# A change to a kernel

A Trainium2 kernel in Tile. Each change is traced through the code before it is run; then its result is given, and at the end why.

## The inputs

From the reference program:

~~~python
D_MODEL = 1024
BATCH = 1
SEQ = 1024
DEPTH = 1
GRID_W = 64
N_MEM = 256
HEAD_DIM = 64
NA_HEADS = 6
NA_WIDTH = NA_HEADS * HEAD_DIM
NA_WIN_ROWS = 8
NA_WIN_COLS = 16
RW_HEADS = 6
RW_WIDTH = RW_HEADS * HEAD_DIM
DECAY_LORA = 64
AAA_LORA = 64
GATE_LORA = 128
MEM_HEADS = 4
MEM_WIDTH = MEM_HEADS * HEAD_DIM
N_BRANCH = 3
N_EXPERTS = 16
EC_CAPACITY = 2
EXPERT_FF = 2 * D_MODEL
RMS_EPS = 1e-6
GN_EPS = 64e-5
IN_WIDTHS = (NA_WIDTH, NA_WIDTH, NA_WIDTH, RW_WIDTH, RW_WIDTH, RW_WIDTH, DECAY_LORA, AAA_LORA, GATE_LORA, MEM_WIDTH, D_MODEL, D_MODEL, D_MODEL)
D_IN = sum(IN_WIDTHS)
kernel_name = 'hybrid_na_rwkv7_mem_ecmoe_encoder'
~~~

The reference program's inputs, by name, type and shape:

~~~text
x: float32 [1, 1024, 1024]
mem: float32 [1, 256, 1024]
norm_mix_g: float32 [1, 1024]
norm_mem_g: float32 [1, 1024]
w_in: float32 [1, 1024, 5888]
na_rpb: float32 [1, 6, 15, 31]
rw_mu_rkv: float32 [1, 2, 3, 384]
rw_mu_w: float32 [1, 2, 64]
rw_mu_a: float32 [1, 2, 64]
rw_w0: float32 [1, 2, 384]
rw_w2: float32 [1, 2, 64, 384]
rw_a0: float32 [1, 2, 384]
rw_a2: float32 [1, 2, 64, 384]
rw_k_k: float32 [1, 384]
rw_k_a: float32 [1, 384]
rw_r_k: float32 [1, 6, 64]
rw_g2: float32 [1, 128, 384]
rw_ln_g: float32 [1, 384]
rw_ln_b: float32 [1, 384]
w_mem_kv: float32 [1, 1024, 512]
w_branch_na: float32 [1, 384, 1024]
w_branch_rw: float32 [1, 384, 1024]
w_branch_mem: float32 [1, 256, 1024]
w_out: float32 [1, 1024, 1024]
norm_ffn_g: float32 [1, 1024]
w_router: float32 [1, 1024, 16]
w_exp_gate: float32 [1, 16, 1024, 2048]
w_exp_up: float32 [1, 16, 1024, 2048]
w_exp_down: float32 [1, 16, 2048, 1024]
norm_final_g: float32 [1024]
~~~

## The kernel

This version passes the check below. Parts that the changes do not touch are left out, as marked.

~~~python
import math
from contextlib import ExitStack
import numpy as np
import concourse.bass as bass
import concourse.tile as tile
from concourse import mybir
from concourse._compat import with_exitstack
import concourse._compat as _compat
def _warn_once_fixed(msg, *args, **kwargs):
    kwargs.pop("level", None)
_compat.warn_once_per_call_stack = _warn_once_fixed
_compat.log.warn_once_per_call_stack = _warn_once_fixed
# ... lines 13 to 15 left out
except Exception:
    pass
# ... lines 18 to 22 left out
OP = mybir.AluOpType
AX = mybir.AxisListType
PSUM = bass.MemoryType.PSUM
DRAM = bass.MemoryType.DRAM
S = 1024
D = 1024
NM = 256
NE = 16
CAP = 128
FF = 2048
KD = 8
NCH = 2
NT = NCH * 64
NSTEP = S // NT
NB = 12 * NCH
CEXP = math.exp(-0.5)
NEG = -1.0e30
RAWB, SPLB = 14, 4
DGE = 8192
LAG = (9, 9, 9, 3, 3, 3, 2, 2, 1)
WOS = (3, 4, 5, 6)
NRV = 5
# ... lines 45 to 51 stand in the diff
NFILL, PER_ROW, TROW, PFB, RES, PRE, ROW0 = 35, 7.0, 8, 2, 24, 26, 10
def shape_constants():
    p = np.arange(128)
    f = np.arange(128)
    ph, fh = p // 64, f // 64
    pt, ft = p % 64, f % 64
    same = ph[:, None] == fh[None, :]
    c = {}
    c["ident"] = (p[:, None] == f[None, :])
    c["cent"] = (p[:, None] == f[None, :]) - same / 64.0
    c["ones128"] = same
    t = np.arange(64)
    strict = t[None, :] > pt[:, None]
    incl = t[None, :] >= pt[:, None]
    c["mscore"] = np.concatenate([strict, incl], 1)
    own = ph[:, None, None] == np.arange(2)[None, :, None]
    c["ownin"] = (own & incl[:, None]).reshape(128, 128)
    c["hsel"] = ph[:, None] == np.arange(2)[None, :]
# ... lines 70 to 76 left out
    for k_, v in c.items():
# ... lines 78 to 80 left out
        cols.append(v)
# ... lines 82 to 87 left out
def lay(inputs):
    a = {k: np.asarray(v) for k, v in inputs.items()}
# ... lines 90 to 102 left out
    o["rpb"] = np.stack([np.concatenate([window_bias(a["na_rpb"][0], rh, ct) for ct in range(3)], 3) for rh in range(2)], 1)
# ... lines 104 to 112 left out
    o["par"] = np.ascontiguousarray(np.concatenate([v for _, v in par], 1))
# ... lines 114 to 121 left out
    return {k: np.ascontiguousarray(v) for k, v in o.items()}
NROW, NCOL, COL0S, CTYPE = 12, (24, 32, 24), (0, 8, 24, 40), (0, 1, 1, 2)
BOFF = [0, 288, 672, 960]
WSUM = sum(NCOL[t] for t in CTYPE)
def window_bias(rpb, rh, ct):
    cg = (0, 1, 3)[ct]
    r, c = 8 * rh + np.arange(8), 16 * cg + np.arange(16)
    kr, kc = 4 * rh + np.arange(NROW), COL0S[cg] + np.arange(NCOL[ct])
# ... lines 130 to 139 left out
def block_kernel(ctx: ExitStack, tc: tile.TileContext, T, out, dbg=None, upto=99):
    nc = tc.nc
    dbg = dbg or {}
    V, A, G, PE, SP = nc.vector, nc.scalar, nc.gpsimd, nc.tensor, nc.sync
    LO, UP = slice(0, 64), slice(64, 128)
    dram = ctx.enter_context(tc.tile_pool(name="dram", bufs=1, space=DRAM))
    def scratch(name, shape):
        if name in dbg:
            return dbg[name]
        t = dram.tile(list(shape), F32, name=name)
# ... lines 150 to 157 left out
    ident = C("ident")
    mhalf = cp.tile([128, 16], F32, name="mhalf")
    V.memset(mhalf, -0.5)
    def row_b(name, pool):
        t = pool.tile([128, D], F32, name="grow")
        src = T[name]
        A.dma_start(t, bass.AP(tensor=src.tensor, offset=src.offset, ap=[[0, 128], [1, D]]))
# ... lines 165 to 168 left out
    pna = scratch("pna", (6, 128, S))
    pvc = scratch("pvc", (3, 128, 16 * WSUM))
    pmq = scratch("pmq", (2, 128, S))
    pgt = scratch("pgt", (24, 128, S))
    pkv = scratch("pkv", (4, 128, NM))
# ... lines 174 to 177 left out
    def rinv_of(ss, dst, n, inv_n, eps):
        t = cp.tile([128, 16], F32, name="rinv_t", bufs=2)
        V.tensor_scalar(t[:, :n], ss, inv_n, eps, op0=OP.mult, op1=OP.add)
        G.tensor_tensor(dst, t[:, :n], mhalf[:, :n], op=OP.pow)
    def newton(y, x, t):
        V.tensor_scalar(y.bitcast(I32), x.bitcast(I32), 1, None, op0=OP.logical_shift_right)
        V.tensor_scalar(y.bitcast(I32), y.bitcast(I32), -1, 0x5f3759df, op0=OP.mult, op1=OP.add)
        for _ in range(3):
            V.tensor_mul(t, y, y)
            V.scalar_tensor_tensor(t, t, -0.5, x, op0=OP.mult, op1=OP.mult)
            V.scalar_tensor_tensor(y, t, 1.5, y, op0=OP.add, op1=OP.mult)
    def split(pool, raw, shape, name, bufs, eng=None):
        hi = pool.tile(shape, F32R, name=name + "h", bufs=bufs)
        lo = pool.tile(shape, F32R, name=name + "l", bufs=bufs)
        split_to(hi, lo, raw, eng)
        return hi, lo
    def split_to(hi, lo, src, eng=None):
        if eng:
            eng.tensor_copy(hi, src)
        else:
            A.activation(hi, src, AF.Copy)
        V.tensor_sub(lo, src, hi.bitcast(F32))
    def mm3(out_, k_, K, lh, ll, rh, rl):
        PE.matmul(out_, lh, rh, start=(k_ == 0), stop=False)
        PE.matmul(out_, ll, rh, start=False, stop=False)
        PE.matmul(out_, lh, rl, start=False, stop=(k_ == K - 1))
# ... lines 204 to 206 left out
    nq = nqx.enter_context(tc.tile_pool(name="nq", bufs=1))
    kt0 = [nq.tile([128, S], F32R, name=f"KT{v}") for v in "hl"]
# ... lines 209 to 212 left out
    def norm_T(pool, tps, src, ntile, grow, hi, lo):
        for i in range(ntile):
            with tc.high_priority(PRI):
                xt = pool.tile([128, D], F32, name="xt", bufs=XTB)
                SP.dma_start(xt, src[i * 128:(i + 1) * 128, :])
            sq = pool.tile([128, D], F32, name="sq", bufs=1)
            ss = pool.tile([128, 2], F32, name="ss", bufs=2)
            A.activation(sq, xt, AF.Square, accum_out=ss[:, 0:1])
            rinv_of(ss[:, 0:1], ss[:, 1:2], 1, 1.0 / D, 1e-6)
            h = pool.tile([128, D], F32, name="h", bufs=2)
            V.scalar_tensor_tensor(h, xt, ss[:, 1:2], grow, op0=OP.mult, op1=OP.mult)
            for b in range(2):
                p = tps.tile([128, 512], F32, name="tr", bufs=5)
                for k in range(4):
                    PE.transpose(p[:, k * 128:(k + 1) * 128], h[:, (4 * b + k) * 128:(4 * b + k + 1) * 128], ident)
                split_to(hi[:, 4 * b:4 * b + 4, i * 128:(i + 1) * 128], lo[:, 4 * b:4 * b + 4, i * 128:(i + 1) * 128],
                         p.rearrange("p (k t) -> p k t", k=4))
    def project(rawp, w, j0, j1, rh, rl, n, func, scale, dst):
        for j in range(j0, j1):
# ... lines 232 to 235 left out
            for s0 in range(0, n, 512):
                m = min(512, n)
                p = pbank()
                for k in range(KD):
                    mm3(p[:, :m], k, KD, wh[:, k], wl[:, k], rh[:, k, s0:s0 + m], rl[:, k, s0:s0 + m])
                with tc.high_priority():
                    po = pp.tile([128, 512], F32, name="po", bufs=2)
                    A.activation(po[:, :m], p[:, :m], func, scale=scale)
                SP.dma_start(dst[j - j0][:, s0:s0 + m], po[:, :m])
    hhi = pp.tile([128, KD, S], F32R, name="hhi")
    hlo = pp.tile([128, KD, S], F32R, name="hlo")
    with tc.tile_pool(name="wp", bufs=1, side="right", reuse_waits="tile") as wp:
        with (tc.tile_pool(name="np", bufs=1, side="right", reuse_waits="tile") as npool,
              tc.tile_pool(name="tps", bufs=1, space=PSUM, reuse_waits="tile") as tps):
            mhi = npool.tile([128, KD, NM], F32R, name="mhi")
            mlo = npool.tile([128, KD, NM], F32R, name="mlo")
# ... lines 252 to 260 left out
            project(wp, T["wkv"], 0, 4, mhi, mlo, NM, AF.Copy, 1.0, pkv)
        with (tc.tile_pool(name="qp", bufs=1, side="right", reuse_waits="tile") as qp,
              tc.tile_pool(name="qps", bufs=1, space=PSUM, reuse_waits="tile") as qps):
            hw0 = qp.tile([128, 12], F32, name="hw0")
            V.tensor_scalar(hw0, par[:, _PAR["w0"][0]:_PAR["a0"][1]], 0.5, None, op0=OP.mult)
            hka = qp.tile([128, 6], F32, name="hka")
            kas = par[:, _PAR["ka"][0]:_PAR["ka"][1]]
            V.tensor_scalar(hka[:, 0:3], kas, 0.5, None, op0=OP.mult)
            V.tensor_scalar(hka[:, 3:6], kas, -0.5, 1.0, op0=OP.mult, op1=OP.add)
            omu = qp.tile([128, 18], F32, name="omu")
            V.tensor_scalar(omu, par[:, _PAR["mu"][0]:_PAR["mu"][1]], -1.0, 1.0, op0=OP.mult, op1=OP.add)
            omw = qp.tile([128, 2], F32, name="omw")
            V.tensor_scalar(omw, par[:, _PAR["muwa"][0]:_PAR["muwa"][1]], -1.0, 1.0, op0=OP.mult, op1=OP.add)
# ... lines 274 to 276 left out
            for j in range(3):
                V.tensor_scalar(bork[:, j], C("ones128"), P_("rk", j), None, op0=OP.mult)
# ... lines 279 to 285 left out
            def row(n, name, bufs):
# ... lines 287 to 291 left out
                G.memset(pf[:, 0:S + 2:S + 1], 0.0)
                for s0 in (0, 512):
                    p = pbank()
                    for k in range(KD):
                        mm3(p, k, KD, wh[:, k], wl[:, k], hhi[:, k, s0:s0 + 512], hlo[:, k, s0:s0 + 512])
                    with tc.high_priority():
                        A.activation(pf[:, 1 + s0:513 + s0], p, AF.Copy)
                return pf
            def mixed(d, pf, om, mu, name, bufs):
                cur, sh = (slice(1, S + 1), slice(0, S)) if d == 0 else (slice(S, 0, -1), slice(S + 1, 1, -1))
                m = qp.tile([128, S], F32, name=name, bufs=bufs)
                A.activation(m, pf[:, cur], AF.Copy, scale=om)
                V.scalar_tensor_tensor(m, pf[:, sh], mu, m, op0=OP.mult, op1=OP.add)
# ... lines 305 to 307 left out
            for d in range(2):
                m = mixed(d, pf, omw[:, d:d + 1], P_("muwa", d), f"ml{d}", 1)
                A.activation(m[LO], m[LO], AF.Tanh)
                ml.append(m)
# ... lines 312 to 319 left out
            for j in range(3):
# ... lines 321 to 333 left out
                for d in range(2):
# ... lines 335 to 341 left out
                    rb = qp.tile([128, 8, 2, 64], F32, name="rb", bufs=1)
                    A.activation(rb.rearrange("p i h c -> p (i h) c"),
                                 rn[:, 1, 16 * d:16 * d + 16, None].to_broadcast([128, 16, 64]), AF.Copy)
                    kn = qp.tile([128, S], F32, name="kn", bufs=1)
                    for b, hs in enumerate(halves):
                        z = qbank()
                        for i in range(4):
                            PE.transpose(z[:, i * 128:(i + 1) * 128], rb[:, 4 * b + i].rearrange("p h c -> p (h c)"), ident)
                        V.scalar_tensor_tensor(kn[:, hs], K[d][:, hs], P_("kk", j), z, op0=OP.mult, op1=OP.mult)
# ... lines 351 to 353 left out
                    A.activation(uu, t1, AF.Identity, scale=hka[:, j:j + 1], bias=hka[:, 3 + j:4 + j])
                    V.tensor_mul(uu, uu, K[d])
                    SP.dma_start(pz[d][6 + j], uu)
                    V.scalar_tensor_tensor(t1, t1, 1.0, kn, op0=OP.add, op1=OP.mult)
# ... lines 358 to 376 left out
        project(wp, T["wt"], 1, 2, hhi, hlo, S, AF.Copy, 1.0, plat)
# ... lines 378 to 380 left out
    rp = rctx.enter_context(tc.tile_pool(name="rp", bufs=1, side="right", reuse_waits="tile"))
    def big():
        return rps.tile([128, 3, 2, 2, 64], F32, name="sc", bufs=1)
    def one():
        return rps.tile([128, 3, 128], F32, name="tr", bufs=2)
# ... lines 386 to 389 left out
    V.tensor_scalar(nsel, C("hsel"), -1.0, None, op0=OP.mult)
    NU, ARB = 3, 3
    Tbd = []
    for i in range(NU):
        t = rp.tile([128, NCH, 3, 2, 64], F32, name=f"Tbd{i}")
        G.memset(t, 0.0)
        Tbd.append(t)
    lob = []
    for i in range(2):
        t = rp.tile([128, NCH, 3, 2, 64], F32, name=f"lob{i}")
        G.memset(t, 0.0)
        lob.append(t)
# ... lines 402 to 412 left out
    def load_unit(u):
# ... lines 414 to 417 left out
        pt = rp.tile([128, 12, NT], F32, name="pt", bufs=2)
        SP.dma_start(pt, pz[d][0:12, :, t0:t0 + NT].rearrange("j p t -> p j t"))
        XV = rp.tile([128, 3, NCH, 64], F32, name="XV", bufs=NU + 1)
        SP.dma_start(XV.rearrange("p j c t -> p j (c t)"), pz[d][12:15, :, t0:t0 + NT].rearrange("j p t -> p j t"))
        raw_in[u] = (ld, pt, XV)
    ch = lambda t: t.rearrange("p j (c t) -> p j c t", c=NCH)
    fl = lambda t: t.rearrange("p j c t -> p (j c) t")
    def prep(u):
        ld, pt, XV = raw_in.pop(u)
        if u + 1 < len(units):
            load_unit(u + 1)
        R, kk, uu, bb = (pt[:, 3 * i:3 * i + 3] for i in range(4))
        o = {}
        def st_E():
            o["E"] = E = rp.tile([128, 3, NCH, 65], F32, name="E", bufs=1)
            A.activation(E, ld, AF.Exp)
            A.activation(ld, ld, AF.Exp, scale=-1.0)
        def st_A():
# ... lines 436 to 439 left out
            for h in range(2):
                V.scalar_tensor_tensor(fl(AR[:, :, :, 1, h]), fl(ch(R)), C("hsel")[:, h:h + 1], fl(E[:, :, :, 1:65]), op0=OP.mult, op1=OP.mult)
        def st_B():
            E, AR = o["E"], o["AR"]
            for h in range(2):
                V.scalar_tensor_tensor(fl(AR[:, :, :, 0, h]), fl(ch(kk)), nsel[:, h:h + 1], fl(E[:, :, :, 0:64]), op0=OP.mult, op1=OP.mult)
        def st_X():
            o["XB"] = XB = rp.tile([128, 3, NCH, 2, 64], F32, name="XB", bufs=NU)
            for h, q in enumerate((LO, UP)):
                V.scalar_tensor_tensor(fl(XB[q, :, :, h]), fl(ch(bb)[q]), 0.5, fl(ld[q, :, :, 1:65]), op0=OP.mult, op1=OP.mult)
# ... lines 450 to 461 left out
        def st_o(c):
            sc, LT, AR = o["sc"], o["LT"], o["AR"]
            for h, q in enumerate((LO, UP)):
                V.tensor_mul(LT[q, c], sc[q, :, 0, h, :], ms[q, 0:1, :].to_broadcast([64, 3, 64]))
            LB = rp.tile([128, 3, 2, 64], F32, name="LB", bufs=2 * ARB)
            V.tensor_mul(LB, sc[:, :, 1], ownin[:, None].to_broadcast([128, 3, 2, 64]))
            for h, q in enumerate((UP, LO)):
                V.tensor_mul(AR[q, :, c, :, h, :], sc[q, :, :, h, :], ms[q, None].to_broadcast([64, 3, 2, 64]))
            o["LB"].append(LB)
# ... lines 471 to 481 left out
        steps = {"E": st_E, "A": st_A, "B": st_B, "X": st_X, "L": st_L, "T": st_T}
        for v in PSEQ.split():
            if v == "|":
                yield
            elif len(v) == 1:
# ... lines 487 to 489 left out
        yield
    def t_inverse(u):
# ... lines 492 to 494 left out
        G.tensor_copy(tt, eye32)
        for j in range(31):
            m, n = j // 4 + 1, 31 - j
            G.tensor_tensor(tm[:, 0:m, 0:n], tt[:, 0:m, j:j + 1].to_broadcast([4 * NB, m, n]),
                            lt[:, j, None, j + 1:32].to_broadcast([4 * NB, m, n]), op=OP.mult)
            G.tensor_tensor(tt[:, 0:m, j + 1:32], tt[:, 0:m, j + 1:32], tm[:, 0:m, 0:n], op=OP.add)
        for _ in range(TROW):
            yield
# ... lines 503 to 505 left out
        yield
# ... lines 507 to 510 left out
        yield
    def chain(u):
        d, s = units[u]
        (XB, XV), pc, AR, LT, LBs, _ = pre.pop(u)
# ... lines 515 to 520 left out
        def keys(c):
            pt = one()
            for j in range(3):
                PE.transpose(pt[:, j], XB[:, j, c].rearrange("p a t -> p (a t)"), ident)
            pv = one()
            for j in range(3):
                for h, q in enumerate((UP, LO)):
                    PE.matmul(pv[q, j, 0:64], XV[:, j, c], ident[:, 64 * h:64 * h + 64], start=True, stop=True)
            bk = rp.tile([128, 3, 128], F32, name="bk", bufs=2)
            A.activation(bk, pt, AF.Copy)
            g = gs[c]
            A.activation(g[UP, :, :, 0, :], pv[UP, :, None, 0:64].to_broadcast([64, 3, 2, 64]), AF.Copy)
            A.activation(g[LO, :, :, 1, :], pv[LO, :, None, 0:64].to_broadcast([64, 3, 2, 64]), AF.Copy)
            bks[c] = bk
        def decay(c):
            sp = rp.tile([128, 3, 64], F32, name="sp", bufs=2)
            for h, q in enumerate((LO, UP)):
                V.tensor_mul(sp[q], gs[c][q, :, 0, h, :], pc[q, :, c].to_broadcast([64, 3, 64]))
            return sp
        keys(0)
        for h in range(2):
            q = slice(64 * h, 64 * h + 32)
            A.activation(LoT[q, :, :, h, 32:64], LT[q, :, :, 32:64], AF.Copy)
        yield
        for c in range(NCH):
            g = gs[c]
            gn = newG()
            gs.append(gn)
            u0 = chb()
            for j in range(3):
                for h, q in enumerate((LO, UP)):
                    PE.matmul(u0[q, j], AR[:, j, c, 0, h, :], g[:, j, 0, h, :], start=True, stop=True)
            u0s = rp.tile([128, 3, 64], F32, name="u0s", bufs=2)
            A.activation(u0s, u0, AF.Copy)
            sp = decay(c)
            yield
# ... lines 557 to 561 left out
            A.activation(u1s, u1, AF.Copy)
            yield
# ... lines 564 to 567 left out
            A.activation(ws, w, AF.Copy)
            yield
# ... lines 570 to 572 left out
            A.activation(g[UP, :, 1, 1, :], u1[UP], AF.Copy)
            if c + 1 < NCH:
                keys(c + 1)
            yield
            sn = chb()
            for j in range(3):
                for h, q in enumerate((LO, UP)):
                    PE.matmul(sn[q, j], bks[c][:, j, 64 * h:64 * h + 64], g[:, j, 1, h, :], start=True, stop=True)
            for j in range(3):
                for h, q in enumerate((LO, UP)):
                    V.scalar_tensor_tensor(gn[q, j, 0, h, :], sn[q, j], pc[q, j, c], sp[q, j], op0=OP.mult, op1=OP.add)
            y = chb()
            for j in range(3):
                for h, q in enumerate((LO, UP)):
                    PE.matmul(y[q, j], g[:, j, 0, h, :], AR[:, j, c, 1, h, :], start=(j == 0), stop=False, skip_group_check=True)
            for j in range(3):
                for h, q in enumerate((LO, UP)):
                    PE.matmul(y[q, j], g[:, j, 1, h, :], LBs[c][:, j, h, :], start=False, stop=(j == 2), skip_group_check=True)
            if d == 0:
                dst = ysb[:, :, c * 64:c * 64 + 64]
            else:
                e = NT - 1 - c * 64
                dst = ysb[:, :, e:(e - 64 if e >= 64 else None):-1]
            A.activation(dst, y, AF.Copy)
            yield
        Gst[d] = gs[NCH]
        SP.dma_start(yrw[d][:, :, ta:ta + NT].rearrange("j p t -> p j t"), ysb)
# ... lines 600 to 606 stand in the diff
        raws, ops = {}, {}
        def load(n):
            if n < len(jobs):
                raws[n] = pp.tile([128, KD, 128], F32, name="wraw", bufs=1)
                SP.dma_start(raws[n], T["wt"][jobs[n][0]])
        def prepw(n):
            if n < len(jobs):
                ops[n] = split(pp, raws.pop(n), [128, KD, 128], "w", 2)
        pend = []
        def evac():
            while pend:
# ... lines 618 to 624 stand in the diff
                    for cg in range(4):
                        w = NCOL[CTYPE[cg]]
                        if cg % 2 == 0:
                            po, a0 = pp.tile([128, 512], F32, name="po", bufs=2), 0
                        A.activation(po[:, a0:a0 + 8 * w].rearrange("p (r c) -> p r c", c=w),
                                     p.rearrange("p (r c) -> p r c", c=64)[:, :, COL0S[cg]:COL0S[cg] + w], AF.Copy)
                        SP.dma_start(pvc[n - 6][:, at + s0 // 64 * w:at + (s0 // 64 + 8) * w], po[:, a0:a0 + 8 * w])
                        at, a0 = at + 16 * w, 8 * w
                    continue
                po = pp.tile([128, 512], F32, name="po", bufs=2)
                A.activation(po, p, fn, scale=sc_)
                SP.dma_start(dst[:, s0:s0 + 512], po)
        load(0)
        prepw(0)
        load(1)
        for n in range(len(jobs)):
            wh, wl = ops.pop(n)
            for s0 in (0, 512):
                p = pbank()
                for k in range(KD):
                    for i, (l, r) in enumerate(((wh, hhi), (wl, hhi), (wh, hlo))):
                        PE.matmul(p, l[:, k], r[:, k, s0:s0 + 512], start=(k == 0 and i == 0), stop=(k == KD - 1 and i == 2))
                        if k == 0 and i == 2:
                            evac()
                        if s0 == 0 and k == 6 and i == 0:
                            prepw(n + 1)
                            load(n + 2)
                        yield
                pend.append((p, n, s0))
        evac()
        while True:
            yield
# ... lines 657 to 659 left out
    with tc.manual_schedule():
        fill = fill_gen()
        tail = 0
        next(fill)
        load_unit(0)
        for _ in range(PRE):
            next(fill)
        rows = done = PRE
        for k in range(-2, len(units)):
            gens = []
            if k >= 0:
                gens.append(chain(k))
            if 0 <= k + 1 < len(units):
                gens.append(t_inverse(k + 1))
            if k + 2 < len(units):
                gens.append(prep(k + 2))
            while gens:
                gens = [g for g in gens if next(g, 0) is None]
                rows += (ROW0 if k < 0 else PER_ROW) if k < len(units) - 2 else (NFILL * 48 - RES - tail) / 28
                tail = done if k < len(units) - 2 else tail
                while done < rows:
                    next(fill)
                    done += 1
        for _ in range(NFILL * 48 + 1 - done):
            next(fill)
# ... lines 685 to 690 left out
    aps = aps_ctx.enter_context(tc.tile_pool(name="aps", bufs=1, space=PSUM, reuse_waits="tile"))
    ap = yctx.enter_context(tc.tile_pool(name="ap_", bufs=1, side="right", reuse_waits="tile"))
    mqx = ExitStack()
    mp = mqx.enter_context(tc.tile_pool(name="mq", bufs=1, reuse_waits="tile"))
    yh = mp.tile([128, KD, S], F32R, name="yh")
    yl = mp.tile([128, KD, S], F32R, name="yl")
    gqx = ExitStack()
    gq = gqx.enter_context(tc.tile_pool(name="gnp", bufs=1, reuse_waits="tile"))
    def abank(tag):
        return aps.tile([128, 2, 512] if tag == "s" else [128, 512], F32, name=tag, bufs=NB_[tag])
    def group_norm():
        g2 = gq.tile([128, 384], F32, name="g2")
        SP.dma_start(g2, T["g2"])
        lg = gq.tile([128, S], F32, name="lg")
        SP.dma_start(lg, plat[0])
        its = [(t0, j) for t0 in (0, 512) for j in range(3)]
        ld = {}
        def load(n):
            if n < len(its):
                t0, j = its[n]
                ld[n] = []
                for nm, src in (("y0", yrw[0]), ("y1", yrw[1]), ("b0", bon[0]), ("b1", bon[1])):
                    t = gq.tile([128, 512], F32, name=nm, bufs=2)
                    SP.dma_start(t, src[j][:, t0:t0 + 512])
# ... lines 715 to 720 stand in the diff
            G.tensor_tensor(y0, y0, y1, op=OP.add)
            G.tensor_tensor(b0, b0, b1, op=OP.add)
            if n == 0:
                A.activation(lg, lg, AF.Tanh, scale=0.5)
                G.tensor_scalar(lg, lg, 0.5, 0.5, op0=OP.mult, op1=OP.add)
            yield
# ... lines 727 to 738 stand in the diff
            yield
            yield
            A.activation(rb, rn[:, :, None].to_broadcast([128, 8, 64]), AF.Copy)
            yield
# ... lines 743 to 754 stand in the diff
            hi = yh[:, 3 + j, t0:t0 + 512]
            A.activation(hi, y1, AF.Copy)
            G.tensor_tensor(yl[:, 3 + j, t0:t0 + 512], y1, hi.bitcast(F32), op=OP.subtract)
    na, bias = {}, {}
    grid = lambda t: t.rearrange("p (r c) -> p r c", c=64)
    def bias_load(m):
# ... lines 761 to 766 stand in the diff
        qb = [ap.tile([128, 2, 4, 128], F32R, name=f"qb{v}", bufs=2) for v in "hl"]
        KT = kt0 if j == 0 else [(ap if j == 1 else nq).tile([128, S], F32R, name=f"KT{v}") for v in "hl"]
        na[j] = [KT, qb]
        for rh in range(2):
            SP.dma_start(q[:, 512 * rh:512 * rh + 512], pna[j][:, 512 * rh:512 * rh + 512])
            if j == 0 and rh == 0:
                bias_load(0)
        if j:
            kt = ap.tile([128, S], F32, name="kt", bufs=1)
            SP.dma_start(kt, pna[3 + j])
        SP.dma_start(VC, pvc[j])
        VW = []
        for c0, ct in zip(COL0S, CTYPE):
            at, w = sum(v.shape[1] for v in VW), NCOL[ct]
            VW.append(VC[:, at:at + 16 * w])
        if j:
            yield
            yield
            for v in (slice(0, 512), slice(512, 1024)):
                A.activation(KT[0][:, v], kt[:, v], AF.Copy)
                G.tensor_tensor(KT[1][:, v], kt[:, v], KT[0][:, v].bitcast(F32), op=OP.subtract)
                yield
        for rh in range(2):
            hi, lo = (v[:, rh].rearrange("p g (r c) -> p g r c", c=16) for v in qb)
            src = q[:, 512 * rh:512 * rh + 512].rearrange("p (r g c) -> p g r c", r=8, g=4)
            A.activation(hi, src, AF.Copy)
            (G if j else V).tensor_tensor(lo, src, hi.bitcast(F32), op=OP.subtract)
# ... lines 794 to 835 stand in the diff
        w = NCOL[CTYPE[cg]]
        r0, c0 = 4 * rh, COL0S[cg]
        n, m = NROW * w, 4 * w
        b0 = BOFF[CTYPE[cg]]
        def tokens(y):
            if y.ndim == 2:
                return y.rearrange("p (r c) -> p r c", c=16)
# ... lines 843 to 876 stand in the diff
        raw = [ap.tile([128, S], F32, name="q", bufs=2) for _ in range(2)]
        for j in range(2):
# ... lines 879 to 886 stand in the diff
        for j in range(2):
            qm.append([ap.tile([128, 2, 4, 128], F32R, name=f"qb{v}", bufs=2).rearrange("p a g t -> p (a g t)") for v in "hl"])
            for v in (slice(0, 512), slice(512, 1024)):
                A.activation(qm[j][0][:, v], raw[j][:, v], AF.Copy)
# ... lines 891 to 957 stand in the diff
    wbp = mqx.enter_context(tc.tile_pool(name="wbp", bufs=1, reuse_waits="tile"))
    def wbr(dt_):
        with tc.high_priority():
            raw = wbp.tile([128, KD, 128], F32, name="wraw", bufs=2)
            SP.dma_start(raw, T["wbr"][dt_])
            if dt_ >= WB0:
                return split(wbp, raw, [128, KD, 128], "w", 2)
        w = [wbp.tile([128, KD, 128], F32R, name=f"w{v}", bufs=2) for v in "hl"]
        for k in range(0, KD, WBK):
            split_to(*(v[:, k:k + WBK] for v in w), raw[:, k:k + WBK])
        return w
    mctx = ExitStack()
    mps = mctx.enter_context(tc.tile_pool(name="mps", bufs=1, space=PSUM, reuse_waits="tile"))
    rawp = ctx.enter_context(tc.tile_pool(name="rawp", bufs=1, side="right", reuse_waits="tile"))
    wo0 = [[rawp.tile([128, 4, 512], F32R, name=f"raw{2 * v + b}") for b in range(2)] for v in range(2)]
    gs = [[[rawp.tile([128, 4, 512], F32R, name=f"raw{4 + 4 * t + 2 * v + b}") for b in range(2)] for v in range(2)]
# ... lines 974 to 976 left out
    def wout_half(n, stage, hs, k0=0, k1=KD):
        for k in range(k0, k1, 2):
            raw = stage.tile([128, KD, 128], F32, name="wraw", bufs=2).rearrange("p (k j) c -> p k (j c)", k=2)
            SP.dma_start(raw, T["wout"][n][:, k:k + 2])
            split_to(*(h[k // 4][:, k % 4:k % 4 + 2] for h in hs), raw)
        return hs
    with tc.tile_pool(name="mt", bufs=1, side="right", reuse_waits="tile") as mt:
        wq = [None, None]
        for dt_ in range(KD):
            wh, wl = wbr(dt_)
            for t0 in range(0, S, 512):
# ... lines 988 to 991 left out
                for b, (k0, n) in enumerate(((0, 3), (6, 2), (3, 3))):
                    gb = (0, 2, 1)[b]
                    p = mbank()
                    for k in range(n):
                        mm3(p, k, n, wh[:, k0 + k], wl[:, k0 + k], yh[:, k0 + k, t0:t0 + 512], yl[:, k0 + k, t0:t0 + 512])
                    if b == 0:
                        V.scalar_tensor_tensor(m, gt[:, gb], 1.0, p, op0=OP.add, op1=OP.mult)
                    else:
                        w = mt.tile([128, 512], F32, name="u", bufs=2)
                        V.scalar_tensor_tensor(w, gt[:, gb], 1.0, p, op0=OP.add, op1=OP.mult)
                        G.tensor_tensor(m, m, w, op=OP.add)
                gh, gl = (v[dt_ // 4][:, dt_ % 4] for v in gs[t0 // 512])
                A.activation(gh, m, AF.Copy, scale=0.5)
                V.scalar_tensor_tensor(gl, m, 0.5, gh.bitcast(F32),
                                       op0=OP.mult, op1=OP.subtract)
# ... lines 1007 to 1011 left out
    def rawt():
        n = nraw[0] % RAWB
        nraw[0] += 1
        return rest.pop(n, None) or (rawp if n < 12 else rawq).tile([128, 2048], F32, name=f"raw{n}")
# ... lines 1016 to 1031 left out
    G.memset(affT, 0.0)
    with tc.tile_pool(name="tp", bufs=1, reuse_waits="tile") as tp:
# ... lines 1034 to 1045 left out
        V.tensor_tensor(wrg, wr, par[:, _PAR["gffn"][0]:_PAR["gffn"][1], None].to_broadcast([128, KD, NE]), op=OP.mult)
# ... lines 1047 to 1055 left out
        def add(s_, p):
# ... lines 1057 to 1061 left out
        def transposed(s_):
            n, i = s_ // 8, s_ % 8
            p = mbank("tr", 2)
            for k in range(4):
                PE.transpose(p[:, k * 128:(k + 1) * 128], x2[i][:, n * 512 + k * 128:n * 512 + (k + 1) * 128], ident)
            hT = tp.tile([128, 4, 128], F32, name="hT", bufs=3)
            A.activation(hT.rearrange("p k t -> p (k t)"), p, AF.Copy)
            aft[s_] = hT
            sq = tp.tile([128, 512], F32, name="sq", bufs=2)
            A.activation(sq, x2[i][:, n * 512:(n + 1) * 512], AF.Square, accum_out=ss[:, i, n:n + 1])
            if n:
                G.tensor_tensor(ss[:, i, 0:1], ss[:, i, 0:1], ss[:, i, 1:2], op=OP.add)
                G.tensor_scalar(ss[:, i, 0:1], ss[:, i, 0:1], 1.0 / D, 1e-6, op0=OP.mult, op1=OP.add)
                G.tensor_tensor(ss[:, i, 2:3], ss[:, i, 0:1], mhalf[:, 0:1], op=OP.pow)
        def logits(s_):
            n, i = s_ // 8, s_ % 8
            hT = aft.pop(s_)
# ... lines 1079 to 1081 left out
            if n:
                st = tp.tile([128, 4], F32, name="st", bufs=2)
                af = tp.tile([128, NE], F32, name="af", bufs=2)
                V.tensor_reduce(st[:, 0:1], pl[:, i], axis=AX.X, op=OP.max)
                V.tensor_scalar(st[:, 1:2], st[:, 0:1], ss[:, i, 2:3], -1.0, op0=OP.mult, op1=OP.mult)
                A.activation(af, pl[:, i], AF.Exp, bias=st[:, 1:2], scale=ss[:, i, 2:3], accum_out=st[:, 2:3])
                aft[i] = af, st
        def affinity(i):
            af, st = aft[i]
            V.reciprocal(st[:, 3:4], st[:, 2:3])
            V.tensor_scalar(af, af, st[:, 3:4], None, op0=OP.mult)
        def by_expert(i):
            pa = mps.tile([NE, 128], F32, name="pa", bufs=1)
            PE.transpose(pa, aft.pop(i)[0], ident)
            V.tensor_copy(affT[half[i // 4], i % 4 * 128:(i % 4 + 1) * 128], pa)
        def normalise(i):
            h = hb[i] if i < 3 else tp.tile([128, D], F32, name=f"h{i % 3}")
            if i < NRV:
                V.scalar_tensor_tensor(h, x2[i], ss[:, i, 2:3], grow, op0=OP.mult, op1=OP.mult)
                A.dma_start(h2d[i * 128:(i + 1) * 128, :], h)
            else:
                A.activation(h, x2[i], AF.Copy, scale=ss[:, i, 2:3])
                G.tensor_tensor(h, h, grow, op=OP.mult)
                hs.append((i, h))
        with tc.manual_schedule():
            nt = 0
            for s_ in range(16 + 2):
# ... lines 1109 to 1121 left out
                if s_ < 16:
                    add(s_, p)
                if s_ - 9 in range(8):
                    affinity(s_ - 9)
                if s_ in WOS:
                    k = 2 * WOS.index(s_)
# ... lines 1128 to 1136 left out
    rawq = ctx.enter_context(tc.tile_pool(name="rawq", bufs=1, side="right", reuse_waits="tile"))
    rest.update((n, rawq.tile([128, 2048], F32, name=f"raw{n}")) for n in range(12, RAWB))
    epx = ExitStack()
    ep = epx.enter_context(tc.tile_pool(name="ep", bufs=1, reuse_waits="tile"))
# ... lines 1141 to 1145 left out
    def piece(n, e, f, b, eng=V):
        raw = first.pop((n, e, f, b), None) or fetch(n, e, f, b)
        hi = ep.tile([128, 2048], F32R, name="ewh", bufs=SPLB)
        lo = ep.tile([128, 2048], F32R, name="ewl", bufs=SPLB)
        A.activation(hi, raw, AF.Copy)
        eng.tensor_tensor(lo, raw, hi.bitcast(F32), op=OP.subtract)
        return hi, lo
    early = {(n, 0, f, b): piece(n, 0, f, b, G) for n, f, b in order[:SPLB]}
# ... lines 1154 to 1156 left out
        V.max(out=tv[:, 8 * r:8 * r + 8], in_=a)
        if r + 1 < CAP // 8:
            V.match_replace(out=b, in_to_replace=tv[:, 8 * r:8 * r + 8], in_values=a, imm_value=-1.0)
        V.max_index(out=ti[:, 8 * r:8 * r + 8], in_max=tv[:, 8 * r:8 * r + 8], in_values=a)
# ... lines 1161 to 1164 left out
    V.tensor_scalar(hii, tf[half[1], ::-1], float(S // 2), None, op0=OP.add)
    keep = tb[:, 2]
    V.tensor_tensor(keep, lov, hiv, op=OP.is_ge)
    V.tensor_sub(loi, loi, hii)
    V.tensor_tensor(hiv, lov, hiv, op=OP.max)
    V.tensor_mul(loi, loi, keep)
    V.tensor_add(hii, hii, loi)
    pi = mbank("tr", 2)
    PE.transpose(pi[:, 0:NE], hiv, ident[:NE, :NE])
    PE.transpose(pi[:, NE:2 * NE], hii, ident[:NE, :NE])
# ... lines 1175 to 1187 left out
    for k_ in seq[:RAWB]:
        if k_ in first:
            raws[k_] = first.pop(k_)
    for k_, (hi, lo) in early.items():
        his[k_], los[k_] = hi, lo
    ts = []
    with tc.tile_pool(name="eps", bufs=1, space=PSUM, reuse_waits="tile") as ps, tc.manual_schedule():
        def bank(tag, bufs):
            return ps.tile([128, 512], F32, name=tag, bufs=bufs)
        def load(n):
# ... lines 1198 to 1200 left out
            elif n - len(seq) < 8:
                i = n - len(seq)
                ts.append(rawt())
                SP.dma_start(ts[i][:, 0:D], acc[i * 128:(i + 1) * 128, :])
        def hi_of(n):
            if n < len(seq) and seq[n] not in his:
                his[seq[n]] = hi = ep.tile([128, 2048], F32R, name="ewh", bufs=SPLB)
                A.activation(hi, raws[seq[n]], AF.Copy)
        def lo_of(n):
            if n < len(seq) and seq[n] not in los:
                los[seq[n]] = lo = ep.tile([128, 2048], F32R, name="ewl", bufs=SPLB)
                V.tensor_sub(lo, raws.pop(seq[n]), his[seq[n]].bitcast(F32))
            load(n + RAWB)
        def gather(e):
            xe = lv.tile([128, D], F32, name="xe")
            G.indirect_dma_start(out=xe, out_offset=None, in_=h2d[:, :],
# ... lines 1217 to 1226 left out
        def gate_up(key, p):
            _, e, f, b = key
            _, xh, xl = xin[e]
# ... lines 1230 to 1235 left out
        def down(key, a, py):
            _, e, f, b = key
# ... lines 1238 to 1274 left out
        for s_ in range(steps + 1):
# ... lines 1276 to 1281 left out
            if s_:
                pt = bank("tr", 2)
# ... lines 1284 to 1348 left out
def kernel(**inputs):
# ... lines 1350 to 1355 left out
    for name, a in lay({k: inputs[k] for k in _NAMES}).items():
        arrays[f"in_{name}_dram"] = a
        T[name] = nc.dram_tensor(f"in_{name}_dram", a.shape, _mybir.dt.from_np(a.dtype), kind="ExternalInput").ap()
# ... lines 1359 to 1363 left out
~~~

## The check

Each version is built for the chip and then run in the instruction-level simulator with its race detector on. The run must end, and the outputs must be finite and agree with the reference within bounds. A version can fail by a data race, a semaphore race, a deadlock, NaN or inf, wrong values, a read of memory that it has not written, or a refusal by the build. The simulator fills memory that was never written with NaN and refuses most reads of bytes that still belong to an earlier tile. Tile gives a tile its slot at its first write; tiles of one tag take their slots in the order in which the code first writes them, while other ready work may be reordered; a deadlock over slots is found when the kernel is built.

## Change 1, to the kernel above

~~~diff
--- before.py
+++ after.py
@@ -45,7 +45,7 @@
 GN0 = 2
 SCB = 1
 WB0, WBK = 2, 4
-PIPE = (("out", 4), ("exp", 1), ("recip", 2), ("trans", 2), ("mix", 3), ("score", 0))
+PIPE = (("lo", 9), ("hi", 8), ("mul", 7), ("spread", 6), ("mix", 5), ("evac", 4), ("trans", 3), ("exp", 2), ("top", 1), ("score", 0))
 NB_ = dict(s=2, tr=2, gn=1, av=1)
 PSEQ = "E A | B X | x0 | r0 | s0 o0 x1 | r1 | s1 o1 L | | T"
 PRI, XTB = None, 3
@@ -600,7 +600,7 @@
         yield
     def fill_gen():
         jobs = []
-        for j0, j1, fn, sc_, dst in ((11, 14, AF.Copy, 0.125, pna[0:3]), (14, 17, AF.Copy, 1.0, pna[3:6]), (17, 20, AF.Copy, 1.0, pvc),
+        for j0, j1, fn, sc_, dst in ((11, 14, AF.Copy, 0.125, pna[0:3]), (14, 17, AF.Copy, -1.0, pna[3:6]), (17, 20, AF.Copy, 1.0, pvc),
                                      (20, 22, AF.Copy, 0.125, pmq), (22, 46, AF.Tanh, 0.5, pgt)):
             jobs += [(j, fn, sc_, dst[j - j0]) for j in range(j0, j1)]
         jobs = jobs[:NFILL]
@@ -618,7 +618,9 @@
                 p, n, s0 = pend.pop()
                 _, fn, sc_, dst = jobs[n]
                 if n == 3:
-                    split_to(*(t[:, s0:s0 + 512] for t in kt0), p)
+                    hi, lo = (t[:, s0:s0 + 512] for t in kt0)
+                    A.activation(hi, p, AF.Copy, scale=sc_)
+                    V.scalar_tensor_tensor(lo, p, sc_, hi.bitcast(F32), op0=OP.mult, op1=OP.subtract)
                     continue
                 if 6 <= n < 9:
                     at = 0
@@ -715,6 +717,7 @@
                     ld[n].append(t)
         load(0)
         yield
+        yield
         for n, (t0, j) in enumerate(its):
             load(n + 1)
             y0, y1, b0, b1 = ld.pop(n)
@@ -727,12 +730,14 @@
             yield
             pcb = abank("gn")
             PE.matmul(pcb, C("cent"), y0, start=True, stop=True)
+            yield
             A.activation(y1, pcb, AF.Copy)
             A.activation(b1, pcb, AF.Square)
             yield
             pn = abank("gn")
             for i in range(4):
                 PE.matmul(pn[:, 2 * i:2 * i + 2], b1[:, i * 128:(i + 1) * 128], C("hsel"), start=True, stop=True)
+            yield
             rn = gq.tile([128, 8], F32, name="grn", bufs=2)
             rinv_of(pn[:, 0:8], rn, 8, 1.0 / 64, 64e-5)
             rb = gq.tile([128, 8, 64], F32, name="grb", bufs=1)
@@ -743,12 +748,15 @@
             pb = abank("gn")
             for i in range(4):
                 PE.transpose(pb[:, i * 128:(i + 1) * 128], rb[:, 2 * i:2 * i + 2].rearrange("p h t -> p (h t)"), ident)
+            yield
             V.tensor_mul(y1, y1, pb)
             yield
             A.activation(y1, y1, AF.Identity, bias=P_("lnb", j), scale=P_("lng", j))
             G.tensor_tensor(y1, y1, b0, op=OP.add)
             pg = abank("gn")
             PE.matmul(pg, g2[:, j * 128:(j + 1) * 128], lg[:, t0:t0 + 512], start=True, stop=True)
+            yield
+            yield
             yield
             V.tensor_mul(y1, pg, y1)
             yield
@@ -761,6 +769,9 @@
         if m < 6:
             bias[m] = ap.tile([128, 2, BOFF[3]], F32, name="bias", bufs=3)
             SP.dma_start(bias[m], T["rpb"][m // 2, m % 2])
+    def negated(m):
+        if m in bias:
+            (G if m else V).tensor_scalar(bias[m], bias[m], -1.0, None, op0=OP.mult)
     def na_load(j):
         q = ap.tile([128, S], F32, name="q", bufs=2)
         VC = ap.tile([128, 16 * WSUM], F32, name="VC", bufs=1)
@@ -794,42 +805,53 @@
             yield
         VT = ap.tile([128, 4, 4, 128], F32, name="VT", bufs=2)
         na[j].append(VT)
-        for cg in range(4):
-            p = abank("tr")
+        for c2 in (0, 2):
+            p = abank("s")
+            for cg in (c2, c2 + 1):
+                w = NCOL[CTYPE[cg]]
+                for i in range(4):
+                    PE.transpose(p[:4 * w, cg - c2, i * 128:(i + 1) * 128], VW[cg][:, 4 * i * w:4 * (i + 1) * w], ident)
+            yield p, VT, c2
+    def v_out(p, VT, c2):
+        if c2 is None:
+            V.tensor_copy(VT, p[:, :, :NM])
+            return
+        for cg in (c2, c2 + 1):
             w = NCOL[CTYPE[cg]]
-            for i in range(4):
-                PE.transpose(p[:4 * w, i * 128:(i + 1) * 128], VW[cg][:, 4 * i * w:4 * (i + 1) * w], ident)
-            src, dst = p[:4 * w].rearrange("p (i c) -> p i c", i=4), VT[:4 * w, cg]
-            if cg % 2:
-                V.tensor_copy(dst, src)
-                yield
-            else:
-                A.activation(dst, src, AF.Copy)
-    def attention(score_of, trans_of, mix_of, tokens):
+            (V.tensor_copy if cg % 2 else A.copy)(VT[:4 * w, cg], p[:4 * w, cg - c2].rearrange("p (i c) -> p i c", i=4))
+    avs, turn = abank("av"), [0]
+    def attention(score_of, top_of, trans_of, evac_of, mix_of, tokens):
         o = {}
         def score():
-            o["st"] = ap.tile([128, 8], F32, name="st", bufs=4)
             score_of(o)
+        def top():
+            o["st"] = ap.tile([128, 8], F32, name="st", bufs=6)
+            top_of(o)
         def exp():
             for h in range(2):
-                A.activation(o["sb"][h], o["e"][h], AF.Exp, bias=o["st"][:, 2 + h:3 + h], scale=1.0, accum_out=o["st"][:, 4 + h:5 + h])
-        def recip():
+                A.activation(o["sb"][h], o["e"][h], AF.Exp, bias=o["st"][:, h:h + 1], scale=-1.0, accum_out=o["st"][:, 4 + h:5 + h])
+        def trans():
             V.reciprocal(o["st"][:, 6:8], o["st"][:, 4:6])
-        def trans():
             trans_of(o)
+        def evac():
+            o["pt"] = ap.tile([128, 2, 384], F32, name="pt", bufs=2)
+            evac_of(o)
         def mix():
-            o["av"] = av = abank("av")
+            turn[0] ^= 256
+            o["av"] = av = avs[:, turn[0]:turn[0] + 256]
             mix_of(o, av)
             for h, q in enumerate((LO, UP)):
                 PE.matmul(av[q, 128:256], o["st"][:, 6 + h:7 + h].to_broadcast([128, 64]), ident, start=True, stop=True)
+        def spread():
             o["rb"] = rb = ap.tile([128, 128], F32, name="rb", bufs=2)
-            A.activation(rb, av[:, 128:256], AF.Copy)
-        def out():
-            y = ap.tile([128, 128], F32, name="y", bufs=3)
-            V.tensor_mul(y, o["av"][:, 0:128], o["rb"])
-            y = tokens(y)
-            A.activation(tokens(yh), y, AF.Copy)
-            G.tensor_tensor(tokens(yl), y, tokens(yh).bitcast(F32), op=OP.subtract)
+            V.tensor_copy(rb, o["av"][:, 128:256])
+        def mul():
+            o["y"] = ap.tile([128, 128], F32, name="y", bufs=3)
+            V.tensor_mul(o["y"], o["av"][:, 0:128], o["rb"])
+        def hi():
+            A.activation(tokens(yh), tokens(o["y"]), AF.Copy)
+        def lo():
+            G.tensor_tensor(tokens(yl), tokens(o["y"]), tokens(yh).bitcast(F32), op=OP.subtract)
         return locals()
     def na_item(j, g):
         rh, cg = g // 4, g % 4
@@ -843,34 +865,33 @@
             return grid(y[:, j])[:, 8 * rh:8 * rh + 8, 16 * cg:16 * cg + 16]
         def score(o):
             KT, qb = na[j][:2]
-            s, st = abank("s"), o["st"]
+            o["s"] = s = abank("s")
             for i, (a, b) in enumerate(((0, 0), (1, 0), (0, 1))):
                 for h, q in enumerate((LO, UP)):
                     PE.matmul(s[:, h, :n], qb[a][q, rh, cg], grid(KT[b][q])[:, r0:r0 + NROW, c0:c0 + w], start=(i == 0), stop=(i == 2))
+        def top(o):
             sb = ap.tile([128, 2, 384], F32, name="sb", bufs=4)
             o["e"] = o["sb"] = [sb[:, h, :n] for h in range(2)]
             for h in range(2):
-                V.tensor_tensor_reduce(out=sb[:, h, :n], in0=s[:, h, :n], in1=bias[2 * j + rh][:, h, b0:b0 + n],
-                                       scale=1.0, scalar=-3.0e38, op0=OP.add, op1=OP.max, accum_out=st[:, h:h + 1])
-            V.tensor_scalar(st[:, 2:4], st[:, 0:2], -1.0, None, op0=OP.mult)
+                V.tensor_tensor_reduce(out=sb[:, h, :n], in0=o["s"][:, h, :n], in1=bias[2 * j + rh][:, h, b0:b0 + n],
+                                       scale=1.0, scalar=3.0e38, op0=OP.add, op1=OP.min, accum_out=o["st"][:, h:h + 1])
         def trans(o):
-            o["pt"] = pt = ap.tile([128, 2, 384], F32, name="pt", bufs=3)
-            for h in range(2):
-                p = abank("tr")
+            o["tr"] = [abank("tr") for h in range(2)]
+            for h, p in enumerate(o["tr"]):
                 for k in range(3):
                     PE.transpose(p[:m, k * 128:(k + 1) * 128], o["sb"][h][:, k * m:(k + 1) * m], ident)
-                if h:
-                    V.tensor_copy(pt[:m, h], p[:m, :384])
-                else:
-                    A.activation(pt[:m, h], p[:m, :384], AF.Copy)
+        def evac(o):
+            for h, p in enumerate(o["tr"]):
+                (V.tensor_copy if h else A.copy)(o["pt"][:m, h], p[:m, :384])
         def mix(o, av):
             for k in range(3):
                 for h, q in enumerate((LO, UP)):
                     PE.matmul(av[q, 0:128], na[j][2][:m, cg, rh + k, 64 * h:64 * h + 64], o["pt"][:m, h, k * 128:(k + 1) * 128],
                               start=(k == 0), stop=(k == 2))
-        return attention(score, trans, mix, tokens)
+        return attention(score, top, trans, evac, mix, tokens)
     kb = [ap.tile([128, 2, NM], F32R, name=f"kb{v}") for v in "hl"]
     qm, vms = [], []
+    qs = [None]
     def mem_load():
         kv = ap.tile([128, S], F32, name="kt", bufs=1).rearrange("p (j m) -> p j m", j=4)
         SP.dma_start(kv, pkv.rearrange("j p t -> p j t"))
@@ -879,8 +900,10 @@
             SP.dma_start(raw[j], pmq[j])
         yield
         yield
-        A.activation(kb[0], kv[:, 0:2], AF.Copy)
-        G.tensor_tensor(kb[1], kv[:, 0:2], kb[0].bitcast(F32), op=OP.subtract)
+        A.activation(kb[0], kv[:, 0:2], AF.Copy, scale=-1.0)
+        V.scalar_tensor_tensor(kb[1], kv[:, 0:2], -1.0, kb[0].bitcast(F32), op0=OP.mult, op1=OP.subtract)
+        yield
+        yield
         yield
         vm = ap.tile([128, 4, 4, 128], F32, name="VT", bufs=2)[:, 0].rearrange("p (m a) t -> p m (a t)", m=2)
         vms.append(vm)
@@ -891,67 +914,79 @@
                 G.tensor_tensor(qm[j][1][:, v], raw[j][:, v], qm[j][0][:, v].bitcast(F32), op=OP.subtract)
                 yield
             if j == 0:
+                p = abank("s")
                 for m in range(2):
-                    p = abank("tr")
                     for i in range(2):
-                        PE.transpose(p[:, i * 128:(i + 1) * 128], kv[:, 2 + i, m * 128:(m + 1) * 128], ident)
-                    V.tensor_copy(vm[:, m], p[:, :256])
-                    yield
-                yield
+                        PE.transpose(p[:, m, i * 128:(i + 1) * 128], kv[:, 2 + i, m * 128:(m + 1) * 128], ident)
+                yield p, vm, None
     def mem_item(j, i):
         ts = slice(i * 128, (i + 1) * 128)
         def tokens(y):
             return y if y.ndim == 2 else y[:, 6 + j, ts]
         def score(o):
-            s, st = abank("s"), o["st"]
+            if i % 2 == 0:
+                qs[0] = abank("s")
+            o["s"] = s = qs[0][:, :, i % 2 * NM:i % 2 * NM + NM]
             for i_, (a, b) in enumerate(((0, 0), (1, 0), (0, 1))):
                 for h, q in enumerate((LO, UP)):
-                    PE.matmul(s[:, h, :NM], qm[j][a][q, ts], kb[b][q, j], start=(i_ == 0), stop=(i_ == 2))
-            V.tensor_reduce(st[:, 0:2], s[:, :, :NM], axis=AX.X, op=OP.max)
-            V.tensor_scalar(st[:, 2:4], st[:, 0:2], -1.0, None, op0=OP.mult)
+                    PE.matmul(s[:, h], qm[j][a][q, ts], kb[b][q, j], start=(i_ == 0), stop=(i_ == 2))
+        def top(o):
+            V.tensor_reduce(o["st"][:, 0:2], o["s"], axis=AX.X, op=OP.min)
             sb = ap.tile([128, 2, 384], F32, name="sb", bufs=4)
-            o["e"], o["sb"] = ([t[:, h, :NM] for h in range(2)] for t in (s, sb))
+            o["e"], o["sb"] = [o["s"][:, h] for h in range(2)], [sb[:, h, :NM] for h in range(2)]
         def trans(o):
-            o["pt"] = pt = ap.tile([128, 2, 384], F32, name="pt", bufs=3)
-            p = abank("tr")
+            o["tr"] = p = abank("tr")
             for h in range(2):
                 for m in range(2):
                     PE.transpose(p[:, (2 * h + m) * 128:(2 * h + m + 1) * 128], o["sb"][h][:, m * 128:(m + 1) * 128], ident)
-            V.tensor_copy(pt[:, :, :NM], p.rearrange("p (h m) -> p h m", h=2))
+        def evac(o):
+            (V.tensor_copy if i % 3 else A.copy)(o["pt"][:, :, :NM], o["tr"].rearrange("p (h m) -> p h m", h=2))
         def mix(o, av):
             for m in range(2):
                 for h, q in enumerate((LO, UP)):
                     PE.matmul(av[q, 0:128], vms[0][:, m, (2 * j + h) * 64:(2 * j + h + 1) * 64],
                               o["pt"][:, h, m * 128:(m + 1) * 128], start=(m == 0), stop=(m == 1))
-        return attention(score, trans, mix, tokens)
+        return attention(score, top, trans, evac, mix, tokens)
     with tc.manual_schedule():
-        for _ in na_load(0):
-            pass
+        for v in na_load(0):
+            if v:
+                v_out(*v)
+        negated(0)
         for m in (1, 2):
             bias_load(m)
         items = [(na_item, j, g) for j in range(3) for g in range(8)] + [(mem_item, j, i) for j in range(2) for i in range(8)]
         side = {0: na_load(1), 8: na_load(2), 16: mem_load()}
         gn = group_norm()
-        live, extra = {}, []
-        for n in range(len(items) + 5):
+        live, extra, pend, negs = {}, [], [], (1, 3, 6, 10, 14)
+        for n in range(len(items) + 10):
             if n in side:
                 extra.append(side[n])
             if n < len(items):
                 f, a, b = items[n]
                 live[n] = f(a, b)
+            for v in pend:
+                v_out(*v)
+            pend = []
+            if n >= GN0:
+                next(gn, 0)
             for part, lag in PIPE:
                 if n - lag in live:
                     live[n - lag][part]()
-            live.pop(n - 4, None)
-            if n in (3, 7, 11):
-                bias_load(n // 4 + 3)
-            extra = [g for g in extra if next(g, 0) is None]
+            live.pop(n - 9, None)
+            if n in (4, 8, 12):
+                bias_load(n // 4 + 2)
+            if n in negs:
+                negated(negs.index(n) + 1)
+            for g in list(extra):
+                v = next(g, 0)
+                if v == 0:
+                    extra.remove(g)
+                elif v:
+                    pend.append(v)
             if n >= GN0:
                 next(gn, 0)
-                next(gn, 0)
-        for g in extra + [gn]:
-            for _ in g:
-                pass
+        for _ in gn:
+            pass
         gqx.close()
     aps_ctx.close()
     yctx.close()
~~~

### Trace

1. Hunks in order.
   - `PIPE` becomes ten stages, lags 9 to 0.
   - Key jobs 3..5 get scale -1.0, and job 3's evacuation into `kt0` is rewritten.
   - `group_norm` gets more yields around its one `gn` bank.
   - `negated(m)` flips `bias` tiles (bufs=3).
   - V transposes move from `tr` to `s` and are evacuated by `v_out`.
   - `avs` is one bank used in two halves.
   - `attention` is split: `st` bufs 4→6, `pt` 3→2, `sb` 4, `rb` 2, `y` 3.
   - `na_item` uses min instead of max.
   - `mem_load` negates `kb`; `mem_item` shares an `s` tile between two items through `qs`.
   - The driver loop uses `pend`, `negs` and `live.pop(n - 9)`.

2. Sign. Is each negation applied exactly once?
   - Job 3 writes `hi` as F32R of -p, then `lo` = p·(-1) - hi, so hi+lo = -p. Jobs 4 and 5 reach `pna[3:6]` through `A.activation(po, p, fn, scale=sc_)`, and `na_load` splits them unchanged.
   - The NA score is thus -q·k. `negated` gives -bias, so the sum is -(s+b), and its minimum is -(max).
   - `exp` computes exp(-1·in + st) = exp(s+b-max). A mask of -1e30 becomes +1e30, below the start value 3.0e38, and exp gives 0.
   - In memory attention `kb[0]` is -k and `kb[1]` is -k - kb[0]. The V slices `kv[:, 2 + i]` stay positive. `tensor_reduce` uses min. The signs agree.

3. Is every bias tile negated between its load and its first use?
   - Bias m is first read by `top` of item 4m, at n = 4m+1. Bias 0 is negated before the loop.
   - `negs` gives m=1 at n=1 (read at 5), m=2 at 3 (9), m=3 at 6 (13), m=4 at 10 (17), m=5 at 14 (21).
   - Loads: n=4 gives 4//4+2=3, n=8 gives 4, n=12 gives 5. Each precedes its negation.
   - Bias 3 takes bias 0's slot. Bias 0's last reader is item 3's `top` at n=4, in `PIPE`, which is issued before `bias_load`. At n=8, item 7's `top` likewise precedes. The new operand is SBUF only, so GpSimd may take it.

4. PSUM count. `s` 2×2 banks, `tr` 2, `gn` 1, `av` 1 make 8, the whole PSUM.

5. `avs` halves: can a later mix spoil an item not yet read?
   - First trip: turn 0→256, so item 0 uses columns 256:512 at n=5, item 1 uses 0:256 at n=6, item 2 uses 256:512 at n=7.
   - At n=7 the order is `mul`(0), `spread`(1), `mix`(2), so both reads of item 0's half are issued before it is overwritten, and Tile orders the write behind them.
   - `mix`(1) at n=6 starts groups with start=True in the bank that still holds item 0. The Trainium skill's PSUM page says first_mm clears written bits over bank × quadrants, not data. Item 0's groups ended at n=5, each with its stop, so nothing adds there later. LO and UP are different quadrants.
   - PE writes one half while VectorE reads the other, which collides in hardware. They are one tile, and Tile serializes same-bank accesses of two engines. Closed by that dependency.

6. `qs` shared tile: bits and slot release.
   - Item 24 (i=0) writes columns 0:256 of both banks at n=24, item 25 columns 256:512 at n=25. Bank h always takes rows LO or UP according to h, so the two row tiles never share a bank. Item 24's six matmuls finish their groups before item 25's start clears the bits, and the scores remain.
   - Readers: `top`(24) at 25, `exp`(24) at 26, `top`(25) at 26, `exp`(25) at 27. Two tiles on, item 28 writes first at n=28, after them all.

7. `s` slots with V transposes between.
   - `na_load(1)` starts at n=0: two waits, two KT halves, two q halves (n=0..5), transposes at n=6 and 7. At n=6 the order is score(6) in X, then p in Y. At n=7 `v_out` reads Y and `top`(6) reads X, then score(7) and the second p follow. Each reuse has its readers issued earlier.
   - `mem_load` starts at 16: yields at 16 to 20, q halves at 21 and 22, p at 23, then 24 and 25, ending at 26. At n=24 `v_out` and `top`(23) come before score(24). Item 24 takes p's slot and item 26 takes item 23's.

8. Are loaded operands ready and slots not reclaimed early?
   - `VT`: the third, from `na_load(2)` (transposes at n=14, 15), is first written by `v_out` at n=15; item 7's mix was n=12. `vm` is written at n=24; item 15's mix was n=20. First readers are item 16's mix at 21 and item 24's at 29.
   - `qb`: `qm[0]` at n=21 replaces na[1]'s pair, last scored at n=15. `qm[1]` at n=24 replaces na[2]'s pair, last scored at n=23. Item 32 reads `qm[1]` at n=32.
   - `kt` and `VC` with bufs=1: VC1 loads after `na_load(0)` has issued its transposes; VC2 at n=8 after those at 7; kv at 16 after kt's reads at 11.

9. Per-item tiles.
   - `st`: written at m+1, last read by mix at m+5, so five live against six.
   - `sb`: m+1 to m+3, four slots. For memory items the first write is `exp` at m+2, still in item order.
   - `tr`: `trans` at m+3, `evac` at m+4; `evac` precedes the next `trans` in `PIPE`, two banks suffice. `pt`: mix(n-5) precedes evac(n-4). `rb`: m+6 to m+7. `y`: m+7 to m+9, `lo` first in the trip, three slots.
   - Every `st` column is written before it is read: 0:2 by `top`, 4:6 by `exp`, 6:8 by `reciprocal`. Columns 2:4 are no longer read.

10. Shapes. `v_out` copies `p[:4 * w, cg - c2]`, 96 or 128 rows by 4×128, all rows transposed; with c2 None it copies [128,2,256] into `vm` [128,2,256]. `pt[:m]` is written and read on the same m rows. `mul` has one PSUM input.

11. `group_norm` yields. Order inside the generator is unchanged: both reads of `pcb` are issued before `pn`, `rinv_of` before `pb`, `tensor_mul` before `pg`, and the last read before the next `pcb`. Leftover steps, if any, would run in `for _ in gn`.

12. Ends. 40 items; the last `lo` is n=48, inside range(50), and `pop(n - 9)` follows `lo`. `extra` is empty after n=26, so dropping it from the final loop loses nothing. `v == 0` is false for None and for a tuple. All ten `PIPE` names are in `locals()`.

13. No fault found. The riskiest new access is the two-half `avs` bank, closed by `mul` preceding `mix` in `PIPE`, same-bank ordering, and first_mm leaving data intact. Residual doubt is whether the builder takes min in `tensor_tensor_reduce`. A pass is forecast.

Verdict before the run: it passes the check (chance of passing: 87 in 100).

### Result

The version passed the check. It also gave the right result on a Trainium2 chip.

## Why change 1 passed

A near version was refused by the build:

~~~text
ValueError: Not enough space for pool "aps" with 18 kb per partition, max_allocated=0 in MemoryType.PSUM. There was 8 banks left
  Pool allocated at kernel.py:693
  line 1394, in kernel: block_kernel(tc, T, out)
~~~

From that version to this one:

~~~diff
--- before.py
+++ after.py
@@ -47,5 +47,5 @@
 WB0, WBK = 2, 4
 PIPE = (("lo", 9), ("hi", 8), ("mul", 7), ("spread", 6), ("mix", 5), ("evac", 4), ("trans", 3), ("exp", 2), ("top", 1), ("score", 0))
-NB_ = dict(s=2, tr=2, gn=1)
+NB_ = dict(s=2, tr=2, gn=1, av=1)
 PSEQ = "E A | B X | x0 | r0 | s0 o0 x1 | r1 | s1 o1 L | | T"
 PRI, XTB = None, 3
@@ -820,4 +820,5 @@
             w = NCOL[CTYPE[cg]]
             (V.tensor_copy if cg % 2 else A.copy)(VT[:4 * w, cg], p[:4 * w, cg - c2].rearrange("p (i c) -> p i c", i=4))
+    avs, turn = abank("av"), [0]
     def attention(score_of, top_of, trans_of, evac_of, mix_of, tokens):
         o = {}
@@ -837,8 +838,9 @@
             evac_of(o)
         def mix():
-            o["av"] = av = aps.tile([128, 256], F32, name="av", bufs=2)
+            turn[0] ^= 256
+            o["av"] = av = avs[:, turn[0]:turn[0] + 256]
             mix_of(o, av)
             for h, q in enumerate((LO, UP)):
-                PE.transpose(av[q, 128:256], o["st"][:, 6 + h:7 + h].to_broadcast([128, 64]), ident)
+                PE.matmul(av[q, 128:256], o["st"][:, 6 + h:7 + h].to_broadcast([128, 64]), ident, start=True, stop=True)
         def spread():
             o["rb"] = rb = ap.tile([128, 128], F32, name="rb", bufs=2)
@@ -956,5 +958,5 @@
         side = {0: na_load(1), 8: na_load(2), 16: mem_load()}
         gn = group_norm()
-        live, extra, pend, turn = {}, [], [], (1, 3, 6, 10, 14)
+        live, extra, pend, negs = {}, [], [], (1, 3, 6, 10, 14)
         for n in range(len(items) + 10):
             if n in side:
@@ -974,6 +976,6 @@
             if n in (4, 8, 12):
                 bias_load(n // 4 + 2)
-            if n in turn:
-                negated(turn.index(n) + 1)
+            if n in negs:
+                negated(negs.index(n) + 1)
             for g in list(extra):
                 v = next(g, 0)
~~~

The tightest place is PSUM. `NB_` gives `s` two tiles of `[128, 2, 512]` (4 banks), `tr` 2, `gn` 1 and `av` 1: exactly the 8 banks. The lines that keep this are `av=1` and `avs, turn = abank("av"), [0]`.

The near version wrote `aps.tile([128, 256], F32, name="av", bufs=2)`. Tile pads a PSUM tile to one bank, so each half-size tile took 2 KiB. The sum became 9 banks, 18 KiB, which matches `18 kb per partition` against `8 banks left`. The rule comes from the Tile padding; the message confirms the total.

One bank for two items is then safe through `turn[0] ^= 256`. At trip 7, item 2 writes columns 256:512 again. By then `spread` of item 0 has been issued in trip 6, and its `mul` comes earlier in trip 7, since `PIPE` puts `mul` before `mix`. Tile orders same-bank accesses of two engines, so the rewrite by TensorE waits for these VectorE reads. The Trainium skill's PSUM page says `first_mm` clears bits, not data, so the other half's finished sums survive. The refusal shows the bank count only; the sharing of halves is supported by the passing run.

The signs also hold: keys and bias are each negated once, before the `min` and `scale=-1.0`.

The trace in hindsight. The forecast was right. Step 4 decided the bank count (4 + 2 + 1 + 1 = 8), and step 5 the two halves of `avs`. Recounted and standing: the `negs` trips against `top` at 5, 9, 13, 17 and 21; the `mem_load` trips 16 to 26; the last `lo` at 48.

Step 2's mask value rests on left-out lines, since the body of `window_bias` is printed only in part and no printed line of it uses `NEG = -1.0e30`. The result settles the doubt left in step 13: the builder takes `min` in `tensor_tensor_reduce`. It also settles on the chip that the shared bank gives right values.

To carry over. When PSUM tags are resized to double-buffer, count each tile as at least one whole bank, whatever its width. If halves of one bank are used instead, check that the old half's last reader is issued before its rewrite and that its accumulation groups have ended.
